# A change to a kernel

A Trainium2 kernel in raw Bass. Each change is traced through the code before it is run; then its result is given, and at the end why.

## The inputs

From the reference program:

~~~python
D_MODEL = 1024
BATCH = 1
SEQ = 128
DEPTH = 2
DEC_BATCH = 1
DEC_SEQ = 512
PAST_LEN = 128
GRID_W = 64
N_BRANCH = 4
BR_W = 256
MLA_H = 4
MLA_NOPE = 64
MLA_ROPE = 32
MLA_V = 64
MLA_Q_LORA = 256
MLA_KV_LORA = 128
GDN_H = 4
GDN_DK = 64
GDN_DV = 64
GDN_CHUNK = 64
SHORT_K = 3
HY_W = 256
HY_BANDS = 16
HY_EMB = 1 + 2 * HY_BANDS
HY_FH = 64
HY_SLOW_DECAY = math.log(1e-2) / 1.5
HY_FAST_DECAY = math.log(1e-2) / 0.3
DA_H = 4
DA_DK = 32
DA_DV = 64
D_FF = 4 * D_MODEL
ROPE_BASE = 10000.0
Q_BLOCK = 128
EPS = 1e-6
IN_SPLITS = (MLA_Q_LORA, MLA_KV_LORA, MLA_ROPE,
             GDN_H * GDN_DK, GDN_H * GDN_DK, GDN_H * GDN_DV, GDN_H * GDN_DV, 2 * GDN_H, 2 * GDN_H,
             3 * HY_W,
             DA_H * 2 * DA_DK, DA_H * 2 * DA_DK, DA_H * DA_DV,
             N_BRANCH * D_MODEL)
kernel_name = 'hybrid_diffusion_prefix_trunk'
~~~

The reference program's inputs, by name, type and shape:

~~~text
x_prompt: float32 [1, 128, 1024]
x_sample: float32 [1, 512, 1024]
cache_mla_ckv: float32 [1, 2, 128, 128]
cache_mla_kpe: float32 [1, 2, 128, 32]
cache_diff_k: float32 [1, 2, 128, 4, 2, 32]
cache_diff_v: float32 [1, 2, 128, 4, 64]
state_gdn: float32 [1, 2, 2, 4, 64, 64]
c: float32 [1, 1024]
c_ctx: float32 [1024]
w_ada: float32 [2, 1024, 6144]
b_ada: float32 [2, 6144]
norm_mix_w: float32 [2, 1024]
norm_mlp_w: float32 [2, 1024]
w_in: float32 [2, 1024, 7088]
mla_q_norm_w: float32 [2, 256]
mla_w_uq: float32 [2, 256, 384]
mla_kv_norm_w: float32 [2, 128]
mla_w_ukv: float32 [2, 128, 512]
gdn_conv_w: float32 [2, 3, 768]
gdn_a_log: float32 [2, 2, 4]
gdn_dt_bias: float32 [2, 2, 4]
gdn_norm_w: float32 [2, 64]
hy_conv_w: float32 [2, 3, 768]
hy_conv_b: float32 [2, 768]
hy_f_w1: float32 [2, 33, 64]
hy_f_b1: float32 [2, 64]
hy_f_w2: float32 [2, 64, 64]
hy_f_b2: float32 [2, 64]
hy_f_w3: float32 [2, 64, 512]
hy_f_freq: float32 [2, 64]
hy_d: float32 [2, 256]
da_lq1: float32 [2, 32]
da_lk1: float32 [2, 32]
da_lq2: float32 [2, 32]
da_lk2: float32 [2, 32]
da_norm_w: float32 [2, 64]
w_branch: float32 [2, 4, 256, 1024]
w_out: float32 [2, 1024, 1024]
mlp_w1: float32 [2, 1024, 4096]
mlp_w2: float32 [2, 4096, 1024]
final_norm_w: float32 [1024]
~~~

## The kernel

This version passes the check below. Parts that the changes do not touch are left out, as marked.

~~~python
import math
from contextlib import ExitStack
import numpy as np
import concourse.bass as bass
from concourse import mybir
F32 = mybir.dt.float32
F32R = mybir.dt.float32r
ALU = mybir.AluOpType
ACT = mybir.ActivationFunctionType
AX = mybir.AxisListType
P = 128
D = 1024
KC = D // P
DEPTH = 2
LAT, CTX = 512, 128
T = LAT + CTX
NT = T // P
SEGS = ((0, LAT), (LAT, T))
HALF = T // 2
KEYS = LAT + 128 + CTX
H = 4
GRID_W = 64
EPS = 1e-6
BANDS = 16
RING = 4
N_EARLY, N_LATE = 16, 32
LANDING = (0, 6, 11, 14, 16)
N_ADA = N_EARLY + N_LATE
N_WIN, N_GATE, N_OUT = 24, 32, 8
GROUPS = 4
N_GROUP = 2 * KC + N_EARLY // GROUPS
BRANCHES = (1, 2, 0, 3)
N_FLOW = 22
PACK = 4
N_TURN = N_LATE + N_EARLY // PACK
B_GATE = N_WIN
B_OUT = B_GATE + N_GATE + N_LATE
B_MLP = B_OUT + N_OUT
N_BLOCKS = B_MLP + GROUPS * N_GROUP
PER_SLOT = N_BLOCKS // RING
def mlp_at(q):
    return B_MLP + q + (q + 2) // 4
# ... lines 43 to 56 stand in the diff
    return g * GROUP_PAIRS if g else WHOLE
def is_first(p):
    return p == first_pair(p // GROUP_PAIRS)
def order_of_highs():
    order = [(0, j) for j in range(2 * WHOLE)]
    for g in range(GROUPS):
        for p in range(first_pair(g), (g + 1) * GROUP_PAIRS):
            order += [(p, n) for n in (FIRST_HIGHS if is_first(p) else NEXT_HIGHS)]
        order += [(g, KC + m) for m in range(KC)]
    return {key: W_MLP + n + 1 for n, key in enumerate(order)}
HIGH_AT = order_of_highs()
CV = LAT + CTX + 2
PAD = CV + 2
def tok_cols(t):
    return t * P if t < NT - 1 else LAT + 2
def layout(fields):
    at, out = 0, {}
    for name, width in fields:
        out[name] = (at, width)
        at += width
    return out, at
PAR, PAR_W = layout([
    ("bada", 48), ("nmix", 8), ("nmlp", 8), ("wab", KC * 32), ("uq", 2 * 384), ("ukv", 512), ("w1", 64), ("w2", 64), ("w3", 512),
    ("ckv_c", 128), ("kpe_c", 128), ("dk_c", 256), ("dv_c", 256), ("s0", 256),
    ("lam", 128), ("danw", 1), ("alog", 8), ("dtb", 8),
    ("qn", 2), ("kvn", 1), ("gcw", 18), ("gnw", 1), ("hcw", 18), ("hcb", 6), ("hb1", 1), ("hb2", 1),
    ("hfr", 1), ("hyd", 2), ("lamc", 2)])
CON, CON_W = layout([
    ("eps", 1), ("eps4", 1), ("sel", 8), ("ones", 128), ("ident", 128), ("blk", 128), ("tri", 256), ("maskt", 256), ("identc", 64), ("negidc", 64),
    ("lvlc", 6 * 128), ("rot", 128), ("cos", LAT), ("sin", LAT), ("wf", 5), ("alt", 1), ("altrow", LAT), ("pick", 16),
    ("fin", 8)])
CON_FIRST = CON["ident"][0]
PAR_FIRST = PAR["wab"][0]
QUART = LAT // 2
DFT, DFT_W = layout([("ce", 2 * 2 * QUART), ("co", 2 * 2 * QUART), ("ci", 2 * 2 * QUART), ("csp", 2 * CTX), ("win", NT * 512), ("z", T)])
TWO_PI_HI = 6.28125
TWO_PI_LO = 2 * math.pi - TWO_PI_HI
ROUND = 12582912.0
DVE_LINKS = 238
ACT_LINKS = 23
class Signal:
    def __init__(self, sem, per_layer, base=0, unit=1):
        self.sem, self.per_layer, self.base, self.unit = sem, per_layer, base, unit
    def nth(self, l, n):
        return self.sem, (l * self.per_layer + (self.base + n)) * self.unit
class Chain:
    def __init__(self, eng, sem, per_layer):
        self.eng, self.sem, self.per_layer, self.n, self.l = eng, sem, per_layer, 0, 0
# ... lines 105 to 108 left out
def trunk(nc, ins, outs, links):
    ctx = ExitStack()
    with ctx:
# ... lines 112 to 143 left out
        z_high = sbr("z_high", [P, KC, T])
        z_low = sbr("z_low", [P, KC, T])
        flow = sb("flow", [P, 2 * T])
        flow_high = sbr("flow_rest", [P, FLOW - 2 * T])
        w_high = sbr("w_high", [P, 2, KC, P])
        w_low = sbr("w_low", [P, 2, KC, P])
# ... lines 150 to 227 left out
        ks = flat_bout(3)[:, 512:1024].rearrange("p (d h v) -> p d h v", d=2, h=4)
# ... lines 229 to 284 left out
        block_done = signal("block_done", N_BLOCKS, RING + N_EARLY)
# ... lines 286 to 413 left out
        op_sum = signal("weight_quadrants_summed", 4 * (PAIRS - WHOLE))
        op_low_in = signal("quadrant_operand_low_ready", 6 * (PAIRS - WHOLE))
        prod_done = signal("quadrant_product_ps", 7 * (PAIRS - WHOLE))
        quad_in = signal("quadrant_sums_taken", 5 * (PAIRS - WHOLE))
        hid_relu = signal("hid_relu_and_first_products_kept", 2 * WHOLE + 4 * (PAIRS - WHOLE))
        hid_square = signal("hid_square", 32)
        hid_high = signal("hid_high", 32)
        hid_ready = signal("hid_ready", 32)
# ... lines 422 to 432 left out
        def low_no(g, q):
            before = (2 * WHOLE + KC + (g - 1) * KC) if g else 0
            return W_MLP + before + (q if q < 2 * WHOLE and g == 0 else q - KC + (0 if g else 2 * WHOLE)) + 1
        def block_low(l, g, q):
            return w_low_in.nth(l, low_no(g, q))
        def op_high(l, p, name):
            return w_high_in.nth(l, HIGH_AT[p, name])
        def op_low(l, p, name):
            if name == "A22":
                return block_done.nth(l, pair_at(p) + 2)
            lows = FIRST_LOWS if is_first(p) else NEXT_LOWS
            return op_low_in.nth(l, 6 * (p - WHOLE) + lows.index(name) + 1)
        def summed(l, p, name):
            return op_sum.nth(l, 4 * (p - WHOLE) + SUMS.index(name) + 1)
        def product_done(l, p, i):
            return prod_done.nth(l, 7 * (p - WHOLE) + i)
        def quadrant_in(l, p, i):
            return quad_in.nth(l, 5 * (p - WHOLE) + i)
        def relu_in(l, p, i):
            return hid_relu.nth(l, 2 * WHOLE + 4 * (p - WHOLE) + i)
        def whole_at(l, j):
            return block_done.nth(l, mlp_at(j) + 1)
        def second_at(l, g, m):
            return block_done.nth(l, mlp_at(KC + m) + g * N_GROUP + 1)
# ... lines 457 to 465 left out
        def op_slots(p, name):
            if name == "S1":
                return of_512(con_high[:, at_s1:at_s1 + 512]), of_512(con_high[:, at_s1 + 512:at_s1 + 1024])
            if name == "S2":
                return of_512(flow_high[:, 0:512]), of_512(flow_high[:, 512:1024])
            if name == "S3":
                return ring_low[:, 0:2, KC:KC + 2, :], ring_low[:, 2:4, KC:KC + 2, :]
            if name == "A22" and p % 2 == 0:
                at = at_t + KC * HALF
                return of_512(par_high[:, at:at + 512]), of_512(con_high[:, at_s1 + 1024:at_s1 + 1536])
            b, k = {"A11": (0, 0), "A12": (0, 4), "A22": (1, 0), "S4": (1, 4)}[name]
            return quad4(w_high[:, b, k:k + 4]), quad4(w_low[:, b, k:k + 4])
        def sum_slot(name):
            if name == "S1":
                return of_512(con[:, at_s1 + 512:at_s1 + 1024])
            if name == "S2":
                return of_512(arena[:, 2 * KC * T + 2 * T + 512:2 * KC * T + 2 * T + 1024])
            if name == "S3":
# ... lines 484 to 505 left out
        T_ORDER = (2, 1, 3, 4)
# ... lines 507 to 541 left out
        def dense_banks(b):
            return psD[:, b, :].rearrange("p (s n) -> p s n", s=2)
# ... lines 544 to 550 left out
        def _(sp):
# ... lines 552 to 554 left out
            def load(l, place, dram, at, subs, more=0):
                sp.wait_ge(block_done.sem, l * N_BLOCKS + more + (N_EARLY + place + 1))
# ... lines 557 to 592 left out
        def _(pool):
# ... lines 594 to 596 left out
            held(pool, block_done.sem, RING + LANDING[-2])
# ... lines 598 to 600 left out
            def low_part(l, n, slot, ready=None):
                pool.wait_ge(*(ready or w_high_in.nth(l, n + 1)))
                step = 2 if l == 0 and n < 2 else KC
                for k in range(0, KC, step):
                    last = g.tensor_tensor(w_low[:, n % 2, k:k + step], ring[:, slot, k:k + step, :],
                                           w_high[:, n % 2, k:k + step].bitcast(F32), ALU.subtract)
# ... lines 607 to 612 left out
            for l in range(DEPTH):
                held(pool, *residual.nth(l, 0))
                held(pool, *block_done.nth(l, 0))
# ... lines 616 to 655 left out
                def scan_keys(n):
# ... lines 657 to 659 left out
                    for d in range(2):
                        kt = ktok[:, tiles_of(s)[d]].rearrange("p (h v) -> p h v", h=H)
                        last = g.tensor_tensor(ks[:, d], kt,
# ... lines 663 to 761 left out
                for g_ in range(GROUPS):
                    for j in (*range(0 if g_ else 2 * WHOLE), *range(KC, 2 * KC)):
# ... lines 764 to 768 left out
        def _(pe):
            mm = nc.tensor.matmul
            def split_part(out, par_, k, w_, x_, first=False, final=False):
                for s in range(2):
                    last = mm(out[:, s, 0:HALF], w_[:, par_, k, :], x_[:, k, s * HALF:(s + 1) * HALF], start=first,
                              stop=final)
                return last
            def split_tile(out, par_, k, x_high, x_low):
                for w_, x_ in ((w_high, x_high), (w_high, x_low), (w_low, x_high)):
                    for s in range(2):
                        last = mm(out[:, s, 0:HALF], w_[:, par_, k, :],
                                  x_[:, k, s * HALF:(s + 1) * HALF], start=k == 0 and x_ is x_high and w_ is w_high,
                                  stop=k == KC - 1 and w_ is w_low)
                return last
            def dense_split(out, par_, x_high, x_low, low_ready, ready=None):
                for k in range(KC):
                    if ready:
                        pe.wait_ge(*ready(k))
                    split_part(out, par_, k, w_high, x_high, k == 0)
                    split_part(out, par_, k, w_high, x_low)
                pe.wait_ge(*low_ready)
                for k in range(KC):
                    last = split_part(out, par_, k, w_low, x_high, False, k == KC - 1)
                last.then_inc(block_done.sem, 1)
# ... lines 793 to 825 left out
            def first_blocks(l, which):
                n = W_MLP if which else 0
                for kk in range(0, KC, 2):
                    for b in range(2):
# ... lines 830 to 833 left out
                        for k in (kk, kk + 1):
                            if b == 0:
                                pe.wait_ge(*h_high_in.nth(l, which * KC + k + 1))
                            split_part(dense_banks(b), b, k, w_high, h_high, k == 0)
                            split_part(dense_banks(b), b, k, w_low, h_high)
                for b in range(2):
                    for k in range(KC):
# ... lines 841 to 844 left out
                        last = split_part(dense_banks(b), b, k, w_high, h_low, False, k == KC - 1)
                    last.then_inc(block_done.sem, 1)
            def win_block(l, n):
                pe.wait_ge(*w_high_in.nth(l, n + 1))
                pe.wait_ge(*dense_out.nth(l, n - 1))
                dense_split(dense_banks(n % 2), n % 2, h_high, h_low, w_low_in.nth(l, n + 1))
            for _ in range(RING):
                pe.nop().then_inc(block_done.sem, 1)
# ... lines 853 to 952 left out
            def gdn(l):
# ... lines 954 to 1152 left out
                def outputs(s):
# ... lines 1154 to 1169 left out
                    if s != 3:
                        pe.wait_ge(*ks_in.nth(l, s + 1 if s < 3 else 4))
                        for d in range(2):
                            for q in range(2):
                                last = mm(free_bank[:, (d * 2 + q) * P:(d * 2 + q + 1) * P],
                                          ks[:, d, 2 * q:2 * q + 2].rearrange("p h v -> p (h v)"),
                                          vn[:, d, 2 * q:2 * q + 2].rearrange("p h v -> p (h v)"), start=True, stop=True)
                    last.then_inc(o_ps.sem, 1)
                tail_parts = [(w_high, k, src) for k in range(KC) for src in (h_high, h_low)]
                tail_parts += [(w_low, k, h_high) for k in range(KC)]
                def projection_parts(a, b):
# ... lines 1181 to 1185 left out
                    for n in range(a, b):
                        w_, k, src = tail_parts[n]
                        last = split_part(aux_banks(1), 0, k, w_, src, n == 0, n == 3 * KC - 1)
                    if b == 3 * KC:
                        last.then_inc(block_done.sem, 1)
# ... lines 1191 to 1290 left out
            def projected(l, i, out):
# ... lines 1292 to 1302 left out
                last.then_inc(block_done.sem, 2)
            def gate_part(l, q):
# ... lines 1305 to 1312 left out
                if c < 4:
                    for k in (2 * c, 2 * c + 1):
                        split_tile(dense_banks(1), i % 2, k, h_high, h_low)
# ... lines 1316 to 1469 left out
            def merge(l):
                pe.wait_ge(*pv_in.nth(l, U))
                for i in range(N_FLOW, N_GATE):
# ... lines 1473 to 1476 left out
                    for k in range(KC):
                        if i == N_FLOW and k == KC // 2:
                            diff_sum(l)
                        split_tile(dense_banks(b), b, k, h_high, h_low)
# ... lines 1481 to 1487 left out
            def out_proj(l):
                for m in range(KC):
# ... lines 1490 to 1494 left out
                    dense_split(aux_banks(m % 2), m % 2, z_high, z_low, w_low_in.nth(l, W_OUT + m + 1),
                                (lambda k: merged_ready.nth(l, k + 1)) if m == 0 else None)
            def quadrant_pair(l, p, early=None):
                def product(i, out, name, b_high, b_low, fresh):
                    w_, rest = op_slots(p, name)
                    pe.wait_ge(*op_high(l, p, name))
                    for k in range(4):
                        for n, src in enumerate((b_high, b_low)):
                            mm(out, w_[:, k // 2, k % 2], src[:, k], start=fresh and k == 0 and n == 0, stop=False,
                               skip_group_check=True)
                    pe.wait_ge(*op_low(l, p, name))
                    for k in range(4):
                        last = mm(out, rest[:, k // 2, k % 2], b_high[:, k], start=False, stop=k == 3,
                                  skip_group_check=True)
                    last.then_inc(prod_done.sem, 1)
                def part(r, c):
                    return b_quadrant(h_high, r, c), b_quadrant(h_low, r, c)
                def total(i):
                    if p == WHOLE:
                        pe.wait_ge(*h_high_in.nth(l, 2 * KC + T_ORDER.index(i) + 1))
                        pe.wait_ge(*h_split.nth(l, 2 * KC + T_ORDER.index(i) + 1))
                    return t_high(i), t_low(i)
                g = p // GROUP_PAIRS
                if p == WHOLE:
                    pe.wait_ge(*hid_relu.nth(l, 2 * WHOLE - 1))
                elif is_first(p):
                    pe.wait_ge(*residual.nth(l, KC + (g - 1) * KC + 7))
                else:
                    pe.wait_ge(*relu_in(l, p - 1, 2))
                product(1, q_x, "A11", *part(0, 0), True)
                product(2, q_y, "S2", *total(2), True)
                if p == WHOLE:
                    pe.wait_ge(*hid_relu.nth(l, 2 * WHOLE))
                elif is_first(p):
                    pe.wait_ge(*residual.nth(l, KC + (g - 1) * KC + 8))
                else:
                    pe.wait_ge(*quadrant_in(l, p - 1, 4))
                product(3, q_q, "S1", *total(1), True)
                if not is_first(p):
                    pe.wait_ge(*quadrant_in(l, p - 1, 5))
                product(4, q_r, "S3", *total(3), True)
                if early is not None:
                    pe.wait_ge(*op_low(l, p, "A22"))
                    early()
                pe.wait_ge(*quadrant_in(l, p, 1))
                product(5, q_x, "A12", *part(1, 0), False)
                pe.wait_ge(*quadrant_in(l, p, 2))
# ... lines 1542 to 1547 stand in the diff
                    rows_of(psA[:, 1, 0:P], ring[:, early_at(j) % RING], j, PACK).then_inc(block_done.sem, 1)
                def turn_early(j):
                    if j == PACK - 1:
                        turn_rows(l, psA[:, 0, bass.ds(g * (2 * PACK), 2 * PACK)], N_LATE, PACK, g)
                if g == 0:
                    first_blocks(l, 1)
                    early(0)
                    for j in range(2, 2 * WHOLE):
# ... lines 1556 to 1561 stand in the diff
                last_pair = (g + 1) * GROUP_PAIRS - 1
                for m in range(KC):
                    pe.wait_ge(*block_high(l, g, KC + m))
                    if m < 2:
# ... lines 1566 to 1573 stand in the diff
                        turn_early(2 + m // 4)
            def mlp(l):
                for g in range(GROUPS):
                    mlp_group(l, g)
            pe.wait_ge(residual.sem, 1)
            for i in range(N_EARLY // RING):
                for j in range(RING):
                    n = i * RING + j
                    if n in LANDING:
                        pe.wait_ge(ring_in[LANDING.index(n)].sem, 16)
                    rows_of(psA[:, i, 0:P], first_weights[:, n * KC:(n + 1) * KC], j, PACK).then_inc(block_done.sem, 1)
                    if i == 1 and j == 1:
                        pe.wait_ge(const_in.sem, 16)
                        first_norm_sum()
            for i in range(N_EARLY // RING):
                pe.wait_ge(first_rows_in.sem, i + 2)
                mm(psA[:, 0, 2 * PACK * i:2 * PACK * (i + 1)], first_rows[:, i * P:(i + 1) * P], c_("sel"), start=True,
                   stop=True).then_inc(turned_ps.sem, 1)
            for l in range(DEPTH):
                hyena(l)
                pe.wait_ge(*hy_done.nth(l, 1))
                gdn(l)
                for n in range(16, 18):
                    win_block(l, n)
                mla(l)
                attention(l)
                merge(l)
                out_proj(l)
                pe.wait_ge(*mod_ready.nth(l, 2))
                norm_sum(l, 0)
                mlp(l)
                pe.wait_ge(*residual.nth(l, 39))
                norm_sum(l, 1)
        @block.scalar
        def _(act):
            a = nc.scalar.activation
            chain = Chain(act, act_chain.sem, links[1])
            def evac(l, n, dst):
                act.wait_ge(*block_done.nth(l, n + 1))
                a(halves(dst), dense_banks(n % 2)[:, :, 0:HALF], ACT.Copy).then_inc(dense_out.sem, 1)
            def evac_apart(l, n, lat, ctx_):
                act.wait_ge(*block_done.nth(l, n + 1))
                src = dense_banks(n % 2)
# ... lines 1617 to 1627 left out
            def high_part(l, place, n, turns=0, back=2):
                j = place % RING
                act.wait_ge(ring_in[j].sem, (l * PER_SLOT + turns + (1 + place // RING + 1)) * 16)
                act.wait_ge(block_done.sem, l * N_BLOCKS + turns * RING + (RING + N_EARLY + place - back + 1))
                a(w_high[:, n % 2], ring[:, j, 0:KC, :], ACT.Copy).then_inc(w_high_in.sem, 1)
            def projection_high(l, i):
                act.wait_ge(*block_done.nth(l, B_GATE + 2 * i))
# ... lines 1635 to 1695 left out
            def gdn(l):
# ... lines 1697 to 1732 left out
                def gate_in(c):
                    act.wait_ge(*block_done.nth(l, 12 + c + 1))
                    a(halves(gz[:, c]), dense_banks(c)[:, :, 0:HALF], ACT.Copy).then_inc(dense_out.sem, 1)
# ... lines 1736 to 1801 left out
                act.wait_ge(*block_done.nth(l, 15))
# ... lines 1803 to 1816 left out
            def gate_part(l, q):
# ... lines 1818 to 1822 left out
                if c == 3:
# ... lines 1824 to 1826 left out
                    a(halves(tg_flow), dense_banks(1)[:, :, 0:HALF], ACT.Tanh, scale=0.5).then_inc(gate_act.sem, 1)
# ... lines 1828 to 1904 left out
                    a(m_q[0:96, hh], psD[0:96, hh % 2, 0:T], ACT.Copy).then_inc(mla_q_in.sem, 1)
                for hh in range(H):
                    act.wait_ge(*mla_k_ps.nth(l, hh + 1))
                    a(m_k[0:64, hh], psD[0:64, hh % 2, 0:KEYS], ACT.Copy).then_inc(mla_k_in.sem, 1)
                for n in range(3):
                    act.wait_ge(*mla_v_ps.nth(l, n + 1))
                    a(m_v[:, 2 * n:2 * n + 2], psA[:, n, :].rearrange("p (t c) -> p t c", t=2), ACT.Copy)\
                        .then_inc(mla_v_in.sem, 1)
                a(d_k[:, :, LAT:T], p_("dk_c").rearrange("p (c t) -> p c t", c=2), ACT.Copy)
                a(d_v[:, 4], p_("dv_c"), ACT.Copy)
                act.wait_ge(*lam_sum.nth(l, 1))
                a(lam_s[:, 68:70], lam_s[:, 64:66], ACT.Exp).then_inc(mla_rs.sem, 1)
                act.wait_ge(*rot_in.nth(l, 1))
                a(m_k[64:96], kpe[64:96].unsqueeze(1).to_broadcast([32, H, KEYS]), ACT.Copy)\
                    .then_inc(mla_k_in.sem, 1)
                evac(l, 22, d_vf[:, 0])
                high_part(l, B_GATE, W_GATE)
                evac(l, 23, d_vf[:, 1])
            def merge(l):
                act.wait_ge(*stored_kv.nth(l, 2))
                for i in range(N_FLOW, N_GATE):
                    high_part(l, B_GATE + 2 * (i + 1), W_GATE + i + 1, 0, 4)
                    projection_high(l, i)
                    if i == N_FLOW:
                        diff_root(l)
                    act.wait_ge(*gate_ps.nth(l, i + 1))
                    if i >= N_FLOW + 2:
                        act.wait_ge(*proj_used.nth(l, i - 1))
                    a(halves(tg[:, i % 2]), dense_banks(i % 2)[:, :, 0:HALF], ACT.Tanh, scale=0.5).then_inc(gate_act.sem, 1)
            def mlp_high(l, q, g):
                if q in (KC, KC + 1):
                    act.wait_ge(*product_done(l, (g + 1) * GROUP_PAIRS - 1, 7 if q > KC else 5))
                    back = 1
                else:
                    back = 2 if q < 2 else mlp_at(q) - mlp_at(q - 2)
                high_part(l, mlp_at(q), W_MLP + q, g * (N_GROUP // RING), back)
            def operand_high(l, p, name):
                if name[0] == "S":
                    act.wait_ge(*summed(l, p, name))
                    src = sum_slot(name)
                else:
                    place = pair_at(p) + (name[1] == "2")
                    act.wait_ge(ring_in[place % RING].sem, (l * PER_SLOT + (1 + place // RING + 1)) * 16)
# ... lines 1948 to 1954 stand in the diff
                a(op_slots(p, name)[0], src, ACT.Copy).then_inc(w_high_in.sem, 1)
            def hidden_high(l, b):
                act.wait_ge(*hid_square.nth(l, b + 1))
                a(z_high[:, b % KC], hid_sq[:, b % 2], ACT.Copy).then_inc(hid_high.sem, 1)
            def hidden_square(l, b, relu):
                act.wait_ge(*relu)
                a(hid_sq[:, b % 2], hid_sq[:, b % 2], ACT.Square).then_inc(hid_square.sem, 1)
            def whole_block(l, j):
                act.wait_ge(*whole_at(l, j))
                if j >= 2:
                    act.wait_ge(*hid_ready.nth(l, j - 1))
                a(halves(hid_sq[:, j % 2]), dense_banks(j % 2)[:, :, 0:HALF], ACT.Relu).then_inc(hid_relu.sem, 1)
                hidden_square(l, j, hid_relu.nth(l, j + 1))
                hidden_high(l, j)
            def first_product(l, p):
                act.wait_ge(*product_done(l, p, 1))
                act.wait_ge(*hid_ready.nth(l, 2 * p - 1))
                a(hid_sq[:, 0, 0:HALF], q_x, ACT.Copy).then_inc(hid_relu.sem, 1)
            def upper_left(l, p):
                act.wait_ge(*product_done(l, p, 5))
                a(hid_sq[:, 0, 0:HALF], q_x, ACT.Relu).then_inc(hid_relu.sem, 1)
            def upper_right(l, p):
                act.wait_ge(*quadrant_in(l, p, 4))
                a(hid_sq[:, 0, HALF:T], hid_sq[:, 0, HALF:T], ACT.Relu).then_inc(hid_relu.sem, 1)
                hidden_square(l, 2 * p, relu_in(l, p, 3))
            def lower_half(l, p, following=None):
                act.wait_ge(*quadrant_in(l, p, 5))
                a(hid_sq[:, 1], hid_sq[:, 1], ACT.Relu).then_inc(hid_relu.sem, 1)
                hidden_square(l, 2 * p + 1, relu_in(l, p, 4))
                if following:
                    first_product(l, following)
                hidden_high(l, 2 * p + 1)
            def total_high(i):
                a(t_high(i), t_sum(i), ACT.Copy).then_inc(h_high_in.sem, 1)
            def mlp_group(l, g):
                at_end = g == GROUPS - 1
# ... lines 1991 to 2008 stand in the diff
                        lower_half(l, p - 1, p)
                    else:
                        first_product(l, p)
                    if (p + 1) % GROUP_PAIRS:
                        for name in NEXT_HIGHS[0:5]:
                            operand_high(l, p + 1, name)
                        upper_left(l, p)
                        operand_high(l, p + 1, "A12")
                        upper_right(l, p)
                        operand_high(l, p + 1, "S4")
                    else:
                        upper_left(l, p)
                        mlp_high(l, KC, g)
                        upper_right(l, p)
                        hidden_high(l, 2 * p)
                        lower_half(l, p)
                for m in range(1, KC):
                    mlp_high(l, KC + m, g)
                    if at_end and m >= 2:
                        square(l, m - 2, 8 + g * 8 + m - 1)
                if at_end:
                    nc.scalar.preload_act_table(ACT.Ln)
                    for m in (KC - 2, KC - 1):
                        square(l, m, 8 + g * 8 + m + 1)
                else:
                    for name in FIRST_HIGHS:
                        operand_high(l, first_pair(g + 1), name)
            def mlp(l):
                for g in range(GROUPS):
                    mlp_group(l, g)
            act.wait_ge(cond_in.sem, 16)
            a(cond_t[:], cond[:], ACT.Tanh, scale=0.5).then_inc(g_tanh.sem, 1)
            act.wait_ge(x_in.sem, 16)
            act.wait_ge(const_in.sem, 16)
            for c in range(KC):
                square(0, c, 0)
            for l in range(DEPTH):
                chain.l, chain.n = l, 0
                root(l, 0)
                win_high(l, 0)
                modulate(l, 0)
                act.wait_ge(const_rest_in.sem, 32)
                hyena(l)
# ... lines 2052 to 2065 left out
        def _(dve):
# ... lines 2067 to 2475 left out
            def gate_part(l, q):
# ... lines 2477 to 2480 left out
                if c == 4:
                    dve.wait_ge(*block_done.nth(l, B_GATE + 2 * i + 2))
# ... lines 2483 to 2618 left out
            def merge(l):
                for i in range(N_FLOW, N_GATE):
# ... lines 2621 to 2623 left out
                    dve.wait_ge(*block_done.nth(l, B_GATE + 2 * i + 2))
# ... lines 2625 to 2628 left out
                    link(v.tensor_tensor(x[:, d], x[:, d], mt, ALU.add))
                    if i < N_GATE - KC:
                        continue
                    link(v.tensor_copy(z_high[:, d], x[:, d]))
                    v.tensor_tensor(z_low[:, d], x[:, d], z_high[:, d].bitcast(F32), ALU.subtract)\
                        .then_inc(merged_ready.sem, 1)
                dve.wait_ge(*turned_ps.nth(l, N_LATE))
                TAIL = (N_GATE - N_FLOW) // 2
                for b, i0, n, step in ((1, 0, N_FLOW, 1), (1, N_FLOW, TAIL, 2), (0, N_FLOW + 1, TAIL, 2)):
                    rows = slice(16 + i0, 16 + i0 + (n - 1) * step + 1, step)
                    src = psD[:, b, 960 + 2 * i0:960 + 2 * (i0 + (n - 1) * step + 1)]
                    src = src.rearrange("p (j s) -> p j s", s=2)[:, 0:(n - 1) * step + 1:step]
                    last = v.tensor_tensor(mod[:, rows], src, p_("bada")[:, rows].unsqueeze(2).to_broadcast([P, n, 2]),
                                           ALU.add)
                link(last)
                v.tensor_scalar(gt_half[:], mod[:, 16:24], 0.5, None, ALU.mult)
                norm_scale(1, "nmlp").then_inc(mod_ready.sem, 1)
                dve.wait_ge(*mod_ready.nth(l, 2))
            def sum_squares(l, c, at_end):
                n = at_end * (KC - 2) + c
                dve.wait_ge(*x_squared.nth(l, (1 + at_end) * KC + c + 1))
                if c > 1:
                    dve.wait_ge(*squares_in.nth(l, n - 1))
                v.tensor_tensor(h[:, c], h[:, c], h[:, c - 1], ALU.add).then_inc(squares_in.sem, 1)
            def out_proj(l):
                for m in range(KC):
                    if m >= 2:
                        sum_squares(l, m - 1, 0)
                    dve.wait_ge(*block_done.nth(l, B_OUT + m + 1))
                    dve.wait_ge(*x_back.nth(l, m + 1))
                    add_residual(x[:, m], aux_banks(m % 2), gt_half[:, m]).then_inc(residual.sem, 1)
            def quadrant_totals(l):
                def total(i, a_, b_, after=None):
                    if after:
                        dve.wait_ge(*h_last.nth(l, 2 * KC + after))
                    v.tensor_tensor(t_sum(i), a_, b_, ALU.subtract).then_inc(h_last.sem, 1)
                def restore(to, r, c):
                    return v.tensor_tensor(restored(to), b_quadrant(h_high, r, c).bitcast(F32),
                                           b_quadrant(h_low, r, c).bitcast(F32), ALU.add)
                dve.wait_ge(*h_split.nth(l, 2 * KC))
                restore(0, 0, 0)
                link(restore(1, 0, 1))
                total(1, restored(1), restored(0))
# ... lines 2672 to 2680 stand in the diff
                v.tensor_tensor(t_low(i), t_sum(i), t_high(i).bitcast(F32), ALU.subtract).then_inc(h_split.sem, 1)
            def hidden_low(l, b):
                dve.wait_ge(*hid_high.nth(l, b + 1))
                v.tensor_tensor(z_low[:, b % KC], hid_sq[:, b % 2], z_high[:, b % KC].bitcast(F32), ALU.subtract)\
                    .then_inc(hid_ready.sem, 1)
            def weight_sum(l, p, name):
                a_, b_ = {"S1": ("A21", "A22"), "S2": ("S1", "A11"), "S3": ("A11", "A21"), "S4": ("A12", "S2")}[name]
                def operand(n):
                    return sum_slot(n) if n[0] == "S" else raw_quadrant(p, n)
                if name == "S1":
                    for place in (pair_at(p), pair_at(p) + 1):
                        dve.wait_ge(ring_in[place % RING].sem, (l * PER_SLOT + (1 + place // RING + 1)) * 16)
                else:
                    dve.wait_ge(*summed(l, p, SUMS[SUMS.index(name) - 1]))
                if not is_first(p):
                    dve.wait_ge(*product_done(l, p - 1, {"S1": 3, "S2": 2, "S3": 4, "S4": 6}[name]))
                elif name == "S4":
                    dve.wait_ge(*(second_at(l, p // GROUP_PAIRS - 1, 7) if p > WHOLE else whole_at(l, 2 * WHOLE - 1)))
                v.tensor_tensor(operand(name), operand(a_), operand(b_), ALU.add if name == "S1" else ALU.subtract)\
                    .then_inc(op_sum.sem, 1)
            def operand_low(l, p, name):
                high, low = op_slots(p, name)
                dve.wait_ge(*op_high(l, p, name))
                if name == "S2":
                    dve.wait_ge(*summed(l, p, "S4"))
                if name == "A22":
                    dve.wait_ge(*block_done.nth(l, pair_at(p)))
                src = sum_slot(name) if name[0] == "S" else raw_quadrant(p, name)
                ins = v.tensor_tensor(low, src, high.bitcast(F32), ALU.subtract)
                if name == "A22":
                    ins.then_inc(block_done.sem, 2)
                else:
                    ins.then_inc(op_low_in.sem, 1)
            def quadrant_pair(l, p):
                upper, lower = hid_sq[:, 0], hid_sq[:, 1]
                more = (p + 1) % GROUP_PAIRS
                def prepare(*names):
                    for n in names if more else ():
                        operand_low(l, p + 1, n)
                def add(*names):
                    for n in names if more else ():
# ... lines 2722 to 2729 stand in the diff
                dve.wait_ge(*product_done(l, p, 2))
                v.tensor_tensor(lower[:, 0:HALF], upper[:, 0:HALF], q_y, ALU.add).then_inc(quad_in.sem, 1)
# ... lines 2732 to 2737 stand in the diff
                v.tensor_tensor(lower[:, HALF:T], lower[:, HALF:T], q_r, ALU.add).then_inc(quad_in.sem, 1)
                add("S3")
                prepare("S1", "A12", "S3")
                dve.wait_ge(*product_done(l, p, 6))
                v.tensor_tensor(upper[:, HALF:T], lower[:, 0:HALF], q_q, ALU.add).then_inc(quad_in.sem, 1)
                add("S4")
                prepare("S2")
                dve.wait_ge(*product_done(l, p, 7))
                v.tensor_tensor(lower[:, 0:HALF], lower[:, 0:HALF], q_r, ALU.add).then_inc(quad_in.sem, 1)
                prepare("A22", "S4")
            def mlp(l):
                quadrant_totals(l)
                for g in range(GROUPS):
                    mlp_group(l, g, g == GROUPS - 1)
            def mlp_group(l, g, at_end):
                def keep_early(j):
                    dve.wait_ge(block_done.sem,
# ... lines 2755 to 2775 stand in the diff
                for p in range(first_pair(g), (g + 1) * GROUP_PAIRS):
                    quadrant_pair(l, p)
                hidden_low(l, (g + 1) * KC - 2)
                hidden_low(l, (g + 1) * KC - 1)
                for m in range(KC):
                    if at_end and m >= 2:
                        sum_squares(l, m - 1, 1)
                    following = first_pair(g + 1)
                    if m == KC - 1 and not at_end:
                        for n in SUMS[0:3]:
                            weight_sum(l, following, n)
                        for n in FIRST_LOWS[0:4]:
                            operand_low(l, following, n)
                        weight_sum(l, following, "S4")
                        operand_low(l, following, "S2")
                    dve.wait_ge(*second_at(l, g, m))
                    dve.wait_ge(*residual.nth(l, g * KC + m + 1))
                    add_residual(x[:, m], dense_banks(m % 2), mod[:, 40 + m]).then_inc(residual.sem, 1)
                    if m == 5:
                        keep_early(PACK - 1)
                if not at_end:
                    operand_low(l, following, "A22")
                    operand_low(l, following, "S4")
            v.memset(cond_pad[:], 0.0)
            v.memset(stage[:], 0.0)
            dve.wait_ge(g_tanh.sem, 1)
            v.scalar_tensor_tensor(out=cond_t[:], in0=cond_t[:], scalar=1.0, in1=cond[:], op0=ALU.add, op1=ALU.mult)\
                .then_inc(first_rows_in.sem, 1)
            dve.wait_ge(first_rows_in.sem, 1)
            v.tensor_scalar(cond_pad[:, :, 2 * PACK - 2:2 * PACK], cond_t[:], 0.5, None, ALU.mult).then_inc(residual.sem, 1)
            for c in range(1, KC):
                dve.wait_ge(*x_squared.nth(0, c + 1))
                if c > 1:
                    dve.wait_ge(squares_in.sem, c - 1)
                v.tensor_tensor(h[:, c], h[:, c], h[:, c - 1], ALU.add).then_inc(squares_in.sem, 1)
            for i in range(N_EARLY // RING):
                dve.wait_ge(block_done.sem, RING + (i + 1) * RING)
                v.tensor_copy(first_rows[:, i * P:(i + 1) * P], psA[:, i, 0:P]).then_inc(first_rows_in.sem, 1)
                if i == 1:
                    dve.wait_ge(x_in.sem, 16)
                    dve.wait_ge(*rstd_ready.nth(0, 1))
                    scale_all()
            for l in range(DEPTH):
# ... lines 2819 to 2911 left out
def lay_out(inp):
# ... lines 2913 to 2975 left out
    early = np.roll(w_ada[:, :N_EARLY], -1, axis=0)
    arrays = {"const": con, "x": xs, "cond": cond, "w_early": early, "w_late": w_ada[:, N_EARLY:], "w_in": blocks(win_cols),
# ... lines 2978 to 2998 left out
~~~

## The check

Each version is built for the chip and then run in the instruction-level simulator with its race detector on. The run must end, and the outputs must be finite and agree with the reference within bounds. A version can fail by a data race, a semaphore race, a deadlock, NaN or inf, wrong values, a read of memory that it has not written, or a refusal by the build. The simulator fills memory that was never written with NaN and refuses most reads of bytes that still belong to an earlier tile.

## Change 1, to the kernel above

~~~diff
--- before.py
+++ after.py
@@ -43,14 +43,14 @@
 def early_at(j):
     return B_MLP + 5 * j + 2
 W_GATE, W_OUT, W_MLP = N_WIN, N_WIN + N_GATE, N_WIN + N_GATE + N_OUT
-WHOLE = 2
+WHOLE = 3
 GROUP_PAIRS = KC // 2
 PAIRS = GROUPS * GROUP_PAIRS
 N_HIGH = W_MLP + 2 * WHOLE + 7 * (PAIRS - WHOLE) + GROUPS * KC
 N_LOW = W_MLP + 2 * WHOLE + GROUPS * KC
-FIRST_HIGHS = ("S1", "S2", "S3", "A11", "A12", "A22", "S4")
+FIRST_HIGHS = ("A11", "A12", "S1", "S2", "S3", "A22", "S4")
 NEXT_HIGHS = ("A11", "A22", "S1", "S2", "S3", "A12", "S4")
-FIRST_LOWS = ("S1", "S3", "A11", "A12", "S2", "S4")
+FIRST_LOWS = ("A11", "A12", "S1", "S3", "S2", "S4")
 NEXT_LOWS = ("A11", "S1", "A12", "S3", "S2", "S4")
 SUMS = ("S1", "S2", "S3", "S4")
 def first_pair(g):
@@ -1542,6 +1542,17 @@
                 product(6, q_q, "S4", *part(1, 1), False)
                 pe.wait_ge(*quadrant_in(l, p, 3))
                 product(7, q_r, "A22", *total(4), False)
+            def second_first(l, g):
+                out = dense_banks(0)
+                for ks in (range(KC - 2), range(KC - 2, KC)):
+                    for k in ks:
+                        pe.wait_ge(*hid_ready.nth(l, g * KC + k + 1))
+                        split_part(out, 0, k, w_high, z_high, k == 0)
+                        split_part(out, 0, k, w_high, z_low)
+                    pe.wait_ge(*block_low(l, g, KC))
+                    for k in ks:
+                        last = split_part(out, 0, k, w_low, z_high, False, k == KC - 1)
+                last.then_inc(block_done.sem, 1)
             def mlp_group(l, g):
                 def early(j):
                     landed(l, early_at(j), g * (N_GROUP // RING))
@@ -1556,6 +1567,8 @@
                         pe.wait_ge(*block_high(l, 0, j))
                         pe.wait_ge(*hid_relu.nth(l, j - 1))
                         dense_split(dense_banks(j % 2), j % 2, h_high, h_low, block_low(l, 0, j))
+                        if j == 5:
+                            early(1)
                 for p in range(first_pair(g), (g + 1) * GROUP_PAIRS):
                     i = p % GROUP_PAIRS
                     quadrant_pair(l, p, (lambda: early(i // 2)) if i % 2 == 0 and (g or i) else None)
@@ -1566,8 +1579,10 @@
                         pe.wait_ge(*(quadrant_in(l, last_pair, 5) if m else relu_in(l, last_pair, 2)))
                     else:
                         pe.wait_ge(*residual.nth(l, KC + g * KC + m - 1))
-                    dense_split(dense_banks(m % 2), m % 2, z_high, z_low, block_low(l, g, KC + m),
-                                (lambda k: hid_ready.nth(l, g * KC + k + 1)) if m == 0 else None)
+                    if m == 0:
+                        second_first(l, g)
+                    else:
+                        dense_split(dense_banks(m % 2), m % 2, z_high, z_low, block_low(l, g, KC + m))
                     if m % 4 == 1:
                         early(2 + m // 4)
                     if m % 4 == 2:
@@ -1948,7 +1963,7 @@
                     if not is_first(p):
                         act.wait_ge(*product_done(l, p - 1, 5 if name == "A12" else 1))
                     elif p == WHOLE:
-                        act.wait_ge(*whole_at(l, 2))
+                        act.wait_ge(*whole_at(l, 2 * WHOLE - 2))
                     else:
                         act.wait_ge(*second_at(l, p // GROUP_PAIRS - 1, 6))
                     src = raw_quadrant(p, name)
@@ -1991,18 +2006,19 @@
                 if g == 0:
                     for j in range(2 * WHOLE):
                         whole_block(l, j)
-                        if j < 2:
+                        if j + 2 < 2 * WHOLE:
                             mlp_high(l, j + 2, 0)
-                        if j == 1:
+                        if j == 2:
                             act.wait_ge(*h_last.nth(l, 2 * KC + 4))
-                            for i in T_ORDER[0:2]:
-                                total_high(i)
-                        if j == 3:
-                            total_high(3)
-                        for name in {1: FIRST_HIGHS[0:3], 2: FIRST_HIGHS[3:6], 3: FIRST_HIGHS[6:7]}.get(j, ()):
-                            operand_high(l, WHOLE, name)
-                        if j == 3:
-                            total_high(4)
+                            total_high(2)
+                            total_high(1)
+                        if j == 4:
+                            for name in FIRST_HIGHS[0:5]:
+                                operand_high(l, WHOLE, name)
+                    total_high(3)
+                    for name in FIRST_HIGHS[5:7]:
+                        operand_high(l, WHOLE, name)
+                    total_high(4)
                 for p in range(first_pair(g), (g + 1) * GROUP_PAIRS):
                     if not is_first(p):
                         hidden_high(l, 2 * (p - 1))
@@ -2672,9 +2688,11 @@
                 dve.wait_ge(*h_last.nth(l, 2 * KC + 1))
                 link(restore(0, 1, 1))
                 total(3, restored(0), restored(1))
+                hidden_low(l, 0)
                 total(2, restored(0), t_sum(1))
                 dve.wait_ge(*h_last.nth(l, 2 * KC + 2))
                 link(restore(1, 1, 0))
+                hidden_low(l, 1)
                 total(4, restored(1), t_sum(2), 3)
             def total_low(l, i):
                 dve.wait_ge(*h_high_in.nth(l, 2 * KC + T_ORDER.index(i) + 1))
@@ -2722,8 +2740,6 @@
                         weight_sum(l, p + 1, n)
                 if not is_first(p):
                     hidden_low(l, 2 * p - 2)
-                prepare("A11")
-                if not is_first(p):
                     hidden_low(l, 2 * p - 1)
                 dve.wait_ge(*hid_ready.nth(l, 2 * p))
                 dve.wait_ge(*relu_in(l, p, 1))
@@ -2732,6 +2748,7 @@
                 dve.wait_ge(*quadrant_in(l, p, 1))
                 dve.wait_ge(*product_done(l, p, 3))
                 v.tensor_tensor(lower[:, HALF:T], lower[:, 0:HALF], q_q, ALU.add).then_inc(quad_in.sem, 1)
+                prepare("A11")
                 add("S1", "S2")
                 dve.wait_ge(*quadrant_in(l, p, 2))
                 dve.wait_ge(*product_done(l, p, 4))
@@ -2755,21 +2772,21 @@
                                 l * N_BLOCKS + g * N_GROUP + (RING + N_EARLY + early_at(j) + 1))
                     keep_rows(psA[:, 1, 0:P], N_LATE)
                 if g == 0:
-                    hidden_low(l, 0)
-                    hidden_low(l, 1)
+                    hidden_low(l, 2)
                     total_low(l, 2)
                     total_low(l, 1)
+                    hidden_low(l, 3)
+                    hidden_low(l, 4)
+                    operand_low(l, WHOLE, "A11")
+                    operand_low(l, WHOLE, "A12")
                     for n in SUMS[0:3]:
                         weight_sum(l, WHOLE, n)
                     operand_low(l, WHOLE, "S1")
                     operand_low(l, WHOLE, "S3")
-                    hidden_low(l, 2)
-                    operand_low(l, WHOLE, "A11")
-                    operand_low(l, WHOLE, "A12")
                     weight_sum(l, WHOLE, "S4")
                     operand_low(l, WHOLE, "S2")
                     total_low(l, 3)
-                    hidden_low(l, 3)
+                    hidden_low(l, 5)
                     total_low(l, 4)
                     operand_low(l, WHOLE, "A22")
                     operand_low(l, WHOLE, "S4")
~~~

### Trace

1. The hunks, in order.
- Constants: `WHOLE` 2 to 3; `FIRST_HIGHS` and `FIRST_LOWS` reordered. They number `w_high_in`, `op_low_in` and every count that uses `WHOLE`.
- PE: new `second_first`, on `dense_banks(0)`, `w_high`/`w_low` parity 0, `z_high`/`z_low`, `hid_ready`, `block_done`.
- PE: `early(1)` after whole block 5, on bank `psA[:, 1]`.
- PE: block m = 0 calls `second_first`.
- ACT: `operand_high` waits `whole_at(l, 2 * WHOLE - 2)`.
- ACT: group 0 schedule of blocks, totals and operands.
- DVE: `hidden_low` 0 and 1 inside `quadrant_totals`.
- DVE: `prepare("A11")` moves behind the third quadrant result.
- DVE: group 0 order of lows and sums.

2. Do the high numbers match ACT's issue order? `HIGH_AT` gives blocks 0..5, then pair 3 as A11, A12, S1, S2, S3, A22, S4, then blocks 8..15. ACT issues `mlp_high` 2, 3, 4, 5 at j = 0..3, five operands at j = 4, then A22 and S4. Pair 3 is both first and last in group 0, so `mlp_high(l, KC, g)` follows. Layer total: 64 + 6 + 7·13 + 32 = 193, as `N_HIGH` says. For later groups ACT loops over `FIRST_HIGHS` itself. The numbers match.

3. Do the low numbers match? Group 0 on DVE issues A11, A12, S1, S3, S2, then A22 (on `block_done`) and S4, which is `FIRST_LOWS`. At a group end, `FIRST_LOWS[0:4]`, S2 and S4 follow the same order. `NEXT_LOWS` starts A11, S1, A12, S3; the moved `prepare("A11")` still precedes `prepare("S1", "A12", "S3")`. Pool's `low_no` gives 0..5 for q = 0..5, 6..13 for q = 8..15, and 14 at the start of group 1 with `before` = 14. All agree.

4. Is `early(1)` in place order? `mlp_at(5)` = B_MLP + 6, `early_at(1)` = B_MLP + 7, and `mlp_at(6)` = B_MLP + 8. The pair loop now starts at p = 3, i = 3, which is odd and issues no early. Thus early 1 occurs exactly once, between block 5 and pair 3. A22's low waits for `pair_at(p)` blocks before it adds 2. `pair_at` is left out; place `mlp_at(6)` fits the uses. Early 2 at +12 follows block 9 at +11. The bank rows are kept only after early 3. This stays consistent.

5. Pair 3 is odd, so A22 now takes `w_high[:, 1, 0:4]`, where pair 2 used the spare slot. Can this overwrite block 5's weights? Block 5 has parity 1. The printed wait is only `whole_at(l, 4)`, but ACT has already run `whole_block(l, 5)`, which waits for `whole_at(l, 5)`. Its low waits for the high, so `w_low[:, 1]` is free as well. A11 and A12 enter parity 0 after block 4. S4's sum waits for `whole_at(l, 2 * WHOLE - 1)`, block 5. The suspicion closes on `act.wait_ge(*whole_at(l, j))`.

6. PSUM reuse at pair 3: product 1 waits for `hid_relu` 5, so block 4's bank has been read; product 3 waits for 6, so block 5's has. The placement of `q_x` to `q_r` is left out, but the wait pairs keep their meaning. DVE's writes to `hid_sq` wait for `hid_ready` 6, and ACT's `first_product` waits for 5.

7. Can the interleaving deadlock? DVE `hidden_low(0)` waits for ACT block 0, which needs PE's `first_blocks` only. ACT block 2 waits for `hid_ready` 1, given by that call. `hidden_low(1)` needs ACT block 1, before the `h_last` wait for 4. ACT then needs `total(4)`, which follows `hidden_low(1)`. DVE's 2, totals 2 and 1, then 3 and 4 need ACT blocks 2, 3, 4; ACT block 4 needs `hid_ready` 3, already produced by `hidden_low(2)`. ACT's A11 and A12 precede DVE's lows; ACT's S1 waits for a sum issued after those lows. ACT block 5 needs `hid_ready` 4. Sum S4 needs PE block 5, whose high was issued at j = 3. Then total 3, hidden 5, total 4, A22 and S4 find their highs in ACT's order total 3, A22, S4, total 4. No cycle appears.

8. Whole block high parts: q = 4 has back 5 − 3 = 2, so block 2 is done; q = 5 has back 6 − 4 = 2, so block 3 is done. Pair 3's places B_MLP + 8 and + 9 reuse slots released by +4 and +5, blocks 3 and 4. Neither needs pair 3 itself.

9. `second_first`: does the split order spoil accumulation? `start` is true only at k = 0 with `w_high` and `z_high`, once for each s in its separate output part. k = 0..5 high, low 0..5, then 6 and 7 high and low; the final flag is at k = 7. The Trainium skill's PSUM page says matmuls without the first flag accumulate where bits are set. All 3·8 products are present. Each k waits for its own `hid_ready`, up to g·8 + 8. `block_low` for KC depends on ACT's `mlp_high`, issued before the last hidden highs, so it cannot block them. The wait before the bank write stands for m = 0.

10. Moved `prepare("A11")`: ACT's A11 high for p + 1 waits only for product 1 of p and ring arrival. DVE's sum S1, which ACT needs for S1 high, follows A11 low without a cycle. A22 still issues the +2 after every raw read on DVE. At group ends, ACT's A11 and A12 wait for second block 6, the last parity 0 reader.

11. Do sums survive until used? S1's low shares `con[:, at_s1 + 512:...]` with its sum. S2's sum reads it first, because all three of `SUMS[0:3]` precede `operand_low` S1. S2's low waits for sum S4. Both hold in the new order.

12. Does `hidden_low(0)` or `(1)`, written to `z_low[:, 0:2]`, hit `restored` or `t_sum`? Likewise ACT now writes `z_high[:, 2]` before its `h_last` wait and `z_high[:, 4]` before total 3. The slot helpers are left out, so nothing printed shows an overlap. ACT already wrote `z_high[:, 0]` while totals were being formed. `restored(1)` is rewritten only after `h_last` 2, and total 4 waits for `h_last` 3, which is total 2. The question stays on unseen lines.

13. Shapes and operands are unchanged in kind: fp32 tensors on DVE, ACT copies, and PE to PSUM. No `link` call is added or removed, so `DVE_LINKS` is unaffected. `hid_high`, `hid_square` and `hid_ready` still total 32.

14. Counters, slots, banks and waits all follow the new `WHOLE`. The riskiest new access is A22 into `w_high[:, 1, 0:4]`, closed by ACT's wait for `whole_at(l, 5)`. The residual doubt is aliasing of the totals with the `z` tiles. The forecast is a pass.

Verdict before the run: it passes the check (chance of passing: 77 in 100).

### Result

The version passed the check. It also gave the right result on a Trainium2 chip.

## Why change 1 passed

A near version deadlocked:

~~~text
DeadlockException: Deadlock detected!
simulate(): machine quiescent with 18 timeline(s) still parked — deadlock:
  core 0 I-1436: parked on SemWait { wait: SyncWait { sync_type: semaphore, id: 237, ant_name: Some("w_high_ready"), wait_mode: sem_ge_imm, wait_value: Some(78), wait_reg: None }, receive_overhead_ns: 35 }
  core 0 I-24561: parked on SemWait { wait: SyncWait { sync_type: semaphore, id: 243, ant_name: Some("quadrant_product_ps"), wait_mode: sem_ge_imm, wait_value: Some(5), wait_reg: None }, receive_overhead_ns: 8 }
[cut]
~~~

From that version to this one:

~~~diff
--- before.py
+++ after.py
@@ -1568,4 +1568,6 @@
                         pe.wait_ge(*hid_relu.nth(l, j - 1))
                         dense_split(dense_banks(j % 2), j % 2, h_high, h_low, block_low(l, 0, j))
+                        if j == 5:
+                            early(1)
                 for p in range(first_pair(g), (g + 1) * GROUP_PAIRS):
                     i = p % GROUP_PAIRS
~~~

The easiest break is the place count. `mlp_at` gives whole blocks 0 to 5 the places 0, 1, 3, 4, 5, 6 after `B_MLP`. `early_at(0)` and `early_at(1)` take 2 and 7, and `mlp_at(6)` is 8.

With `WHOLE = 3`, group 0's only pair is p = 3, so i = 3 is odd and the pair loop issues no early block. Place 7 is counted only by `if j == 5: early(1)`.

The near version lacks exactly that call. Likely chain: `block_done` stays one short, so DVE parks in `dve.wait_ge(*block_done.nth(l, pair_at(p)))` for "A22", ahead of the pair's quadrant results. PE's product 5 needs `quadrant_in(l, p, 1)`. ACT waits for `quadrant_product_ps` 5, which is product 5 of pair 3 in layer 0. `HIGH_AT` gives pair 3 the values 71 to 77 and block 8 the value 78, so the wait for `w_high_ready` 78 is for block 8's high part. `upper_left` precedes `mlp_high(l, KC, g)`, so it is never issued. The message confirms the values 78 and 5, while the DVE and PE waits are cut from it.

The deciding rule comes from the code: every place must be counted in `block_done`, by an instruction that does not itself depend on a wait for a count beyond it; otherwise that wait is never met.

The trace in hindsight. The forecast was right. Step 4 decided it: odd i = 3 leaves early 1 to the call after block 5, and A22's low waits for `pair_at(p)` blocks. It did not follow what a missing count would stop.

Step 1 is loose in "moves behind the third quadrant result", which holds only if the results are counted by product. The new `prepare("A11")` follows the write after product 3, which is the second increment of `quad_in`; the first follows product 2. Step 3 uses only its order before `prepare("S1", "A12", "S3")` and step 10 its order before `add("S1", "S2")`, so they stand.

Steps 4 and 6 rest partly on the unprinted `pair_at` and bank placement. Step 12 left the aliasing of totals and z tiles open. The simulator run found no race there, and the chip run gave the right result, which proves no ordering.

To carry over. When a change moves the split between whole blocks and pairs, walk every place number up to the first pair and name the instruction that raises `block_done` for it, interleaved early blocks included.
